# A change to a kernel

A Trainium2 kernel in Tile. Each change is traced through the code before it is run; then its result is given, and at the end why.

## The inputs

From the reference program:

~~~python
D_MODEL = 1024
BATCH = 1
SEQ = 512
DEPTH = 2
HEAD_DIM = 64
ATTN_GROUPS = ((128, 1), (512, 4), (2048, 16))
N_GROUPS = len(ATTN_GROUPS)
HEADS_PER_GROUP = 6
N_ATTN_HEADS = N_GROUPS * HEADS_PER_GROUP
ATTN_WIDTH = N_ATTN_HEADS * HEAD_DIM
ATTN_OUT_WIDTH = HEADS_PER_GROUP * HEAD_DIM
NUM_BUCKETS = 32
MAX_DISTANCE = 2048
RET_HEADS = 4
RET_QK_DIM = 256
RET_V_DIM = 2 * RET_QK_DIM
RET_QK_WIDTH = RET_HEADS * RET_QK_DIM
RET_V_WIDTH = RET_HEADS * RET_V_DIM
RET_CHUNK = 128
ROPE_BASE = 10000.0
D_FF = -(-8 * D_MODEL // (3 * 256)) * 256
ALPHA = (2 * DEPTH) ** 0.25
BETA = (8 * DEPTH) ** -0.25
LN_EPS = 1e-5
GN_EPS = 1e-5
SPLIT_SIZES = (ATTN_WIDTH, ATTN_WIDTH, ATTN_WIDTH,
               RET_QK_WIDTH, RET_QK_WIDTH, RET_V_WIDTH, RET_V_WIDTH,
               D_MODEL, D_MODEL)
IN_COLS = sum(SPLIT_SIZES)
SPLIT_POINTS = tuple(int(v) for v in np.cumsum(SPLIT_SIZES)[:-1])
kernel_name = "hybrid_dilated_attn_retention_deepnorm"
def setup_inputs(seed: int = 0) -> dict:
    key = jax.random.key(seed)
    ks = jax.random.split(key, 14)
    f32 = jnp.float32
    def nrm(k, shape, scale):
        return jax.random.normal(k, shape, f32) * scale
    return {
        "x": nrm(ks[0], (BATCH, SEQ, D_MODEL), 1.0),
        "rel_bias": nrm(ks[1], (NUM_BUCKETS, N_ATTN_HEADS), 0.2),
        "w_in": nrm(ks[2], (DEPTH, D_MODEL, IN_COLS), D_MODEL ** -0.5),
        "b_in": nrm(ks[3], (DEPTH, IN_COLS), 0.02),
        "w_attn_proj": nrm(ks[4], (DEPTH, ATTN_OUT_WIDTH, D_MODEL), BETA * ATTN_OUT_WIDTH ** -0.5),
        "w_ret_proj": nrm(ks[5], (DEPTH, RET_V_WIDTH, D_MODEL), BETA * RET_V_WIDTH ** -0.5),
        "w_out": nrm(ks[6], (DEPTH, D_MODEL, D_MODEL), BETA * D_MODEL ** -0.5),
        "ln1_g": 1.0 + nrm(ks[7], (DEPTH, D_MODEL), 0.02),
        "ln1_b": nrm(ks[8], (DEPTH, D_MODEL), 0.02),
        "w_ffn_gate": nrm(ks[9], (DEPTH, D_MODEL, D_FF), D_MODEL ** -0.5),
        "w_ffn_up": nrm(ks[10], (DEPTH, D_MODEL, D_FF), D_MODEL ** -0.5),
        "w_ffn_down": nrm(ks[11], (DEPTH, D_FF, D_MODEL), BETA * D_FF ** -0.5),
        "ln2_g": 1.0 + nrm(ks[12], (DEPTH, D_MODEL), 0.02),
        "ln2_b": nrm(ks[13], (DEPTH, D_MODEL), 0.02),
    }
def setup_inputs(seed=0):
    import zlib
    import numpy as np
    out = dict(_drawn_inputs(seed))
    spreads = {}
    factors = {'rel_bias': 8.0, 'b_in': 8.0}
    for name, (base, spread) in spreads.items():
        noise = np.random.default_rng([zlib.crc32(name.encode()), seed]).standard_normal(out[name].shape)
        drawn = base * np.exp(spread * noise) if base else spread * noise
        out[name] = __import__('jax').numpy.asarray(drawn.astype(out[name].dtype))
    for name, factor in factors.items():
        out[name] = (out[name] * factor).astype(out[name].dtype)
    return out
~~~

## The kernel

This version passes the check below. Parts that the changes do not touch are left out, as marked.

~~~python
import math
from collections import deque
from contextlib import ExitStack
import numpy as np
import concourse.bass as bass
import concourse.tile as tile
from concourse import mybir
from concourse._compat import with_exitstack
F32 = mybir.dt.float32
F32R = mybir.dt.float32r
AF = mybir.ActivationFunctionType
ALU = mybir.AluOpType
PSUM = bass.MemoryType.PSUM
DRAM = bass.MemoryType.DRAM
P = 128
S = 512
D = 1024
KD = D // P
NI = S // P
DEPTH = 2
HD = 64
HPG = 6
NG = 3
GW = HPG * HD
AW = NG * GW
NB = 32
# ... lines 27 to 29 left out
RV = 512
FF = 2816
COLS = 11648
C_QA, C_KA, C_VA = 0, AW, 2 * AW
# ... lines 34 to 46 left out
def hybrid_kernel(ctx, tc, x, rel_bias, w_in, b_in, w_attn_proj, w_ret_proj, w_out,
# ... lines 48 to 51 left out
    keep = ctx.enter_context(tc.tile_pool(name="keep", bufs=1))
    xop = ctx.enter_context(tc.tile_pool(name="xop", bufs=1))
    rawp = ctx.enter_context(tc.tile_pool(name="rawp", bufs=10))
# ... lines 55 to 61 stand in the diff
    mhalf = keep.tile([P, 1], F32, name="mhalf")
    dve.memset(mhalf, -0.5)
    def mm(ps, a, b, start, stop):
        pe.matmul(ps, lhsT=a, rhs=b, start=start, stop=stop, skip_group_check=True)
# ... lines 66 to 71 left out
    def hilo(src, hi, lo):
        act.copy(out=hi, in_=src)
        dve.tensor_tensor(out=lo, in0=src, in1=hi.bitcast(F32), op=ALU.subtract)
    def raw(name="raw"):
        return rawp.tile([P, 1024], F32, tag="raw", name=name)
    def work(name):
# ... lines 78 to 87 stand in the diff
        t = sm.tile([P, 1], F32, tag="rt", name="rt")
        dve.tensor_scalar(ve, var, EPS, None, op0=ALU.add)
        pool.tensor_tensor(out=y, in0=ve, in1=mhalf, op=ALU.pow)
# ... lines 91 to 94 left out
    side, rate, credit = deque(), [1.0], [0.0]
# ... lines 96 to 101 left out
    def pace(us):
        rate[0], credit[0] = len(side) / us, 0.0
    def drain():
        while side:
# ... lines 106 to 113 stand in the diff
    def operand_tiles():
        return {n: xop.tile([P, 2, 4, 256], F32R, tag=n, name="xo") for n in ANAMES}
    def a_operands(blk, xo, nk=4):
        def put(n, src):
            hilo(src, xo[n][:, 0, :nk], xo[n][:, 1, :nk])
        put("A11", blk["A11"])
        put("A12", blk["A12"])
        s = raw("sch").rearrange("p (k t) -> p k t", k=4)[:, :nk]
        dve.tensor_tensor(out=s, in0=blk["A21"], in1=blk["A22"], op=ALU.subtract)
        put("S1", s)
        dve.tensor_tensor(out=s, in0=s, in1=blk["A11"], op=ALU.subtract)
        put("S2", s)
        dve.tensor_tensor(out=s, in0=s, in1=blk["A12"], op=ALU.add)
        put("S4", s)
        dve.tensor_tensor(out=blk["A21"], in0=blk["A11"], in1=blk["A21"], op=ALU.subtract)
# ... lines 129 to 168 stand in the diff
                ps[c] = psum("ps")
            a = xo[an]
            for q in range(np_):
                for k in range(4):
# ... lines 173 to 184 stand in the diff
            for a in range(2):
                if i in FIRST:
                    ps[c, a] = psum("ps")[:, :n]
                ts_ = slice(a * P, (a + 1) * P)
                for j, ((h, l), k) in enumerate(ks):
                    p_ = ps[c, a]
                    mm(p_, a_[:, 0, j, ts_], h[:, k], i in FIRST and j == 0, False)
# ... lines 192 to 198 stand in the diff
            pass
    def staggered(groups, n=3):
        groups = list(groups)
        for g in groups[:n]:
            next(g)
            next(g)
        for g in groups:
            run(g)
    def block_src(w, k0, nk, c1, c2, n):
        def src(b, u, r):
            half = sum(nk)
            k = k0 + (half if b[1] == "2" else 0) + sum(nk[:u])
            c = c1 if b[2] == "1" else c2
            return [(r, w[:, k:k + nk[u], c:c + n])]
# ... lines 213 to 249 stand in the diff
    bias_r = drp.tile([P, HPG * (L0 + 2 * L1)], F32, name="bias_r")
    v_d = drp.tile([S, AW], F32, name="v_d")
    y_d = drp.tile([RH * NI * P, S], F32, name="y_d")
    g_d = drp.tile([2, KD * P, S], F32, name="g_d")
    spill = drp.tile([S, D], F32, name="spill")
    def bias_vectors():
        tab = sm.tile([NB + 1, NG * HPG], F32, tag="tab", name="tab", bufs=1)
        dve.memset(tab[NB:NB + 1], NEG)
        pool.dma_start(tab[:NB], rel_bias)
        hots = [work("hot") for _ in range(NG)]
        parts = ((0, 0, L0), (1, L0, L1), (2, L0 + L1, L1))
        for g, o, n in parts:
            pool.dma_start(hots[g][:NB + 1, :n], c_hot[:, o:o + n])
        def one(g, o, n):
            hot = hots[g]
            px = psum()
            mm(px[:HPG, :n], tab[:, g * HPG:(g + 1) * HPG], hot[:NB + 1, :n], True, True)
            bv = work("bv")
            dve.tensor_copy(bv[:HPG, :n], px[:HPG, :n])
            pool.dma_start(bias_d[:, o:o + n], bv[:HPG, :n])
        ops = [lambda a=a: one(*a) for a in parts]
        return ops + [lambda: pool.dma_start(bias_r, bias_d.rearrange("h n -> (h n)").partition_broadcast(P))]
    bflat = bias_r[:]
    def toeplitz(h, off, n):
# ... lines 274 to 280 stand in the diff
        def scores(i, od):
            tk = slice(i * P, (i + 1) * P)
            pxs = [psum() for _ in range(2)]
# ... lines 284 to 300 left out
        def turn(i, od):
            pxs, s, j0 = wrk[i, od]
            sT = wk.tile([P, 2, 2 * P], F32, tag="w2", name="sT")
            for hh, px in enumerate(pxs):
                for j in range(j0, 2):
                    pe.transpose(px[:, (2 + j) * P:(3 + j) * P], s[:, hh, j * P:(j + 1) * P], ident)
                act.copy(out=sT[:, hh, j0 * P:], in_=px[:, (2 + j0) * P:])
            wrk[i, od] = (pxs, sT, j0)
        def values(i, od):
# ... lines 310 to 316 stand in the diff
        fa = sm.tile([P, 2, NI, 2], F32, tag="fa", name="fa", bufs=2)
        mb = sm.tile([P, NI, 4], F32, tag="mb", name="mb", bufs=2)
        wb = sm.tile([P, NI, 2], F32, tag="wb", name="wb", bufs=2)
# ... lines 320 to 356 left out
        ops = []
        order = ((0, scores), (2, values), (1, turn)) if hp < 2 else ((1, turn), (0, scores), (1, values))
        for t in range(len(blocks) + 2):
            for lag, f in order:
                if 0 <= t - lag < len(blocks):
                    ops.append(lambda f=f, b=blocks[t - lag]: f(*b))
                elif t >= len(blocks):
                    ops.append(nothing)
            if t == 0:
                ops += [nothing] * 2
# ... lines 367 to 386 stand in the diff
        def plus(o_, i_, b):
            act.activation(out=o_, in_=i_, func=AF.Identity, bias=b)
        heads = [{} for _ in range(RH)]
        lay = ExitStack()
        yap = lay.enter_context(tc.tile_pool(name="yap", bufs=1))
        yaT = yap.tile([P, NG, S], F32, name="yaT")
# ... lines 393 to 397 left out
        def slot(name="op", dt=F32R):
            return opp.tile([P, 2, S], dt, tag="op", name=name)
        def rotary(h):
            cq, ck = C_QR + h * RQ, C_KR + h * RQ
            def src(b, u, r):
                k = 4 if b[1] == "2" else 0
                t = P if b[2] == "2" else 0
                v = r.rearrange("p k (q c) -> p k q c", q=2)
                return [(v[:, :, j], w_l[:, k:k + 4, c + t:c + t + P]) for j, c in enumerate((cq, ck))]
# ... lines 407 to 427 left out
            for j in range(2):
# ... lines 429 to 437 left out
                for t in (t1, t3):
                    o_ = slot("rot")
                    hilo(t, o_[:, 0], o_[:, 1])
# ... lines 441 to 470 stand in the diff
            def left(i, t):
                vr[i] = slot("vr")
                hilo(t, vr[i][:, 0], vr[i][:, 1])
            def gate(i, t):
                if i // 2 not in pairs:
# ... lines 476 to 492 stand in the diff
                px = psum()
                for _ in range(WARM):
                    mm(px, warm[:, :P], warm, True, True)
# ... lines 496 to 519 stand in the diff
                    b = aw.tile([P, 2, 2 * P], F32, tag="bias", name="bias")
                    pool.dma_start(b[:, 0], toeplitz(h, 0, 2 * P))
                    pool.dma_start(b[:, 1, :P], toeplitz(h, L0, P))
                    pool.dma_start(b[:, 1, P:], toeplitz(h, L0 + L1, P))
# ... lines 524 to 535 stand in the diff
            load_bias(0)
            qk = {}
            pairs = [(hp, g) for hp in range(HPG // 2) for g in range(NG)]
# ... lines 539 to 541 left out
                def src(b, u, r):
                    k = 4 if b[1] == "2" else 0
                    c0 = C_KA if b[2] == "2" else C_QA
                    v = r.rearrange("p k (q c) -> p k q c", q=n)
                    return [(v[:, :, j], w_l[:, k:k + 4, c0 + c:c0 + c + P]) for j, c in enumerate(cols)]
# ... lines 547 to 584 left out
            for n, (lo, hi) in enumerate(((0, 2), (2, 4), (4, 6), (6, 8), (8, 9))):
                run(qk_group(pairs[lo:hi]))
                while done < HPG // 2 and hi >= 3 * done + 3:
                    hp = done
                    done += 1
# ... lines 590 to 596 stand in the diff
                    pace((22, 32, 36)[hp])
            side.extend([nothing] * 4 + tail[:1] + [nothing] * 4 + tail[1:2] + [nothing] * 3 + tail[2:])
            pace(42)
# ... lines 600 to 603 left out
            drain()
        with tc.tile_pool(name="ret", bufs=1) as rp:
# ... lines 606 to 621 left out
            def ret_outputs(h):
                ys = {}
                def one(i):
                    po = psum()
                    for j in range(i + 1):
                        sl, o = heads[h]["p"][j], (i - j) * P
                        vr = heads[h]["v"][j]
                        mm3(po, sl[:, 0, o:o + P], sl[:, 1, o:o + P], vr[:, 0], vr[:, 1], j == 0, j == i)
                    st = sm.tile([P, 6], F32, tag="st", name="st")
                    mv = sm.tile([P, 2], F32, tag="mv", name="mv")
# ... lines 632 to 638 stand in the diff
                    px = psum()
                    for t in range(NI):
                        pe.transpose(px[:, t * P:(t + 1) * P], ys[i][:, t * P:(t + 1) * P], ident)
                    o_ = work("yt")
                    act.copy(out=o_, in_=px)
                    nc.sync.dma_start(y_d[h * RV:(h + 1) * RV, i * P:(i + 1) * P].rearrange("(t p) s -> p t s", p=P),
# ... lines 645 to 652 stand in the diff
                    c = (C_GB if b[2] == "2" else C_GA) + d * P
                    return [(r, w_l[:, k:k + 4, c:c + 256])]
                right = Right(src, [(4, 256)])
                s_ = [slot("sg", F32) for _ in range(2)]
                sn = {}
# ... lines 658 to 675 left out
            for h in range(RH):
                if h:
                    pace(18)
# ... lines 679 to 686 stand in the diff
            pace(50)
            for d in range(0, KD, 2):
                run(gate_group(d))
            drain()
# ... lines 691 to 706 stand in the diff
            for n, h, hf in (("A11", 0, 0), ("A12", 1, 0), ("A21", 0, 1), ("A22", 1, 1)):
                t = raw("yr").rearrange("p (k t) -> p k t", k=4)
# ... lines 709 to 725 stand in the diff
                    act.mul(out=v, in_=p2, mul=-1.0)
# ... lines 727 to 735 stand in the diff
            l = wp.tile([P, 1024], F32R, tag="wlo", name="wlo")[:, :NG * 256].rearrange("p (a b) -> p a b", a=NG)
            hilo(rw, h, l)
            for e in range(2):
                cs = slice(e * P, (e + 1) * P)
                ps = psum("ps")
                for t in range(NG):
# ... lines 742 to 785 stand in the diff
                def ev(i, a, ps):
                    t, hf, lead = {1: (a, 0, 1), 2: (a, 0, 0), 5: (2 + a, 1, 1), 6: (a, 1, 1), 3: (a, 1, 0),
                                   7: (2 + a, 1, 0), 4: (2 + a, 0, 1)}[i]
                    o_ = xt[:, t, hf * 512:(hf + 1) * 512]
                    op = ALU.subtract if i in (6, 7) else ALU.add
                    if first and lead:
                        dve.scalar_tensor_tensor(out=o_, in0=o_, scalar=ALPHA, in1=ps, op0=ALU.mult, op1=op)
                    else:
                        dve.tensor_tensor(out=o_, in0=o_, in1=ps, op=op)
                    if last and i in (2, 3, 7, 4):
                        dve.bn_stats(out=stats[t][:, hf], in_=o_)
# ... lines 797 to 812 stand in the diff
                    w = wg_l if b[2] == "2" else wu_l
                    return [(r, w[:, k:k + 4, f * P:f * P + 256])]
                right = Right(src, [(4, 256)])
                sn = {}
                top, bot = ht[:, f:f + 2, :256], ht[:, f:f + 2, 256:]
                def ev(i, a, ps):
# ... lines 819 to 828 left out
                    elif i == 7:
                        dve.tensor_tensor(out=bot, in0=sn[5], in1=p2, op=ALU.subtract)
                        act.activation(out=bot, in_=bot, func=AF.Silu)
# ... lines 832 to 844 stand in the diff
                a, b = slice(f0, f0 + n), slice(f0 + n, f1)
                a_operands({"A11": ht[:, a, :256], "A12": ht[:, b, :256], "A21": ht[:, a, 256:], "A22": ht[:, b, 256:]}, ho, n)
                last = part == len(FPARTS) - 1
# ... lines 848 to 856 stand in the diff
    return np.where(dist < me, dist, np.minimum(large, NB - 1)).astype(np.int32)
def _constants():
# ... lines 859 to 867 left out
    hot = np.zeros((NB + 1, L0 + 2 * L1), np.float32)
# ... lines 869 to 874 left out
    b1 = np.where(rel1 >= 0, bk, NB)
    b2 = np.where((rel1 >= 0) & (rel1 % 4 == 0), bk, NB)
    hot[b0, i0] = 1.0
# ... lines 878 to 883 left out
def kernel(**inputs):
# ... lines 885 to 895 left out
    for name, a in arrays.items():
        args.append(nc.dram_tensor(name, a.shape, mybir.dt.from_np(a.dtype), kind="ExternalInput").ap())
    args.append(nc.dram_tensor("out", (S, D), F32, kind="ExternalOutput").ap())
# ... lines 899 to 902 left out
~~~

## The check

Each version is built for the chip and then run in the instruction-level simulator with its race detector on. The run must end, and the outputs must be finite and agree with the reference within bounds. A version can fail by a data race, a semaphore race, a deadlock, NaN or inf, wrong values, a read of memory that it has not written, or a refusal by the build. The simulator fills memory that was never written with NaN and refuses most reads of bytes that still belong to an earlier tile. Tile gives a tile its slot at its first write; tiles of one tag take their slots in the order in which the code first writes them, while other ready work may be reordered; a deadlock over slots is found when the kernel is built.

## Change 1, to the kernel above

~~~diff
--- before.py
+++ after.py
@@ -55,7 +55,7 @@
     wp = ctx.enter_context(tc.tile_pool(name="wp", bufs=4))
     wk = ctx.enter_context(tc.tile_pool(name="wk", bufs=6))
     sm = ctx.enter_context(tc.tile_pool(name="sm", bufs=4))
-    bcp = ctx.enter_context(tc.tile_pool(name="bcp", bufs=2))
+    bcp = ctx.enter_context(tc.tile_pool(name="bcp", bufs=1))
     drp = ctx.enter_context(tc.tile_pool(name="drp", bufs=1, space=DRAM))
     psm = ctx.enter_context(tc.tile_pool(name="psm", bufs=8, space=PSUM))
     ident = keep.tile([P, P], F32, name="ident")
@@ -78,10 +78,15 @@
         return wk.tile([P, S], F32, tag="w2", name=name)
     def rows(w):
         return w.rearrange("(k p) c -> p k c", p=P)
-    def bcast(src, n):
-        b = bcp.tile([P, S], F32, tag="bc", name="bc")
-        pool.dma_start(b[:, :n], src.partition_broadcast(P))
-        return b[:, :n]
+    def bcast(srcs):
+        b = bcp.tile([P, 1152], F32, tag="bc", name="bc")
+        o, out_ = 0, []
+        for src in srcs:
+            n = src.shape[0]
+            pool.dma_start(b[:, o:o + n], src.partition_broadcast(P))
+            out_.append(b[:, o:o + n])
+            o += n
+        return out_
     def rstd_of(var):
         ve = sm.tile([P, 1], F32, tag="ve", name="ve")
         y = sm.tile([P, 1], F32, tag="ry", name="ry")
@@ -106,8 +111,8 @@
             side.popleft()()
     def nothing():
         pass
-    ORDER = ((1, "A11", "B11"), (2, "A12", "B21"), (5, "S1", "P1"), (6, "S2", "P2"),
-             (3, "S4", "B22"), (7, "S3", "P3"), (4, "A22", "P4"))
+    ORDER = ((1, "A11", "B11"), (2, "A12", "B21"), (5, "S1", "P1"), (3, "S4", "B22"),
+             (6, "S2", "P2"), (7, "S3", "P3"), (4, "A22", "P4"))
     CHAIN = {1: "A", 6: "A", 7: "A", 4: "A", 2: "X", 5: "C", 3: "C"}
     FIRST = (1, 2, 5)
     ANAMES = ("A11", "A12", "S1", "S2", "S4", "S3", "A22")
@@ -129,40 +134,57 @@
         put("S3", blk["A21"])
         put("A22", blk["A22"])
     class Right:
+        HOME = {"P1": "B11", "P2": "B11", "P4": "B11", "P3": "B12"}
+        ADD = {"P1": "B12", "P2": "B22", "P4": "B21", "P3": "B22"}
         def __init__(self, src, shapes):
-            self.shapes = shapes
-            self.t = {}
-            for n in ("B11", "B21", "P1", "B22", "P3"):
-                for u in range(len(shapes)):
-                    r = self.view(raw(), u)
-                    first = {"P1": "B11", "P3": "B12"}.get(n, n)
-                    for sl, ap in src(first, u, r):
+            self.src, self.shapes, self.t = src, shapes, {}
+        def load(self, *names):
+            for n in names:
+                for u in range(len(self.shapes)):
+                    r = self.t[n, u] = self.view(raw(), u)
+                    for sl, ap in self.src(n, u, r):
                         nc.sync.dma_start(sl, ap)
-                    if n in ("P1", "P3"):
-                        for sl, ap in src({"P1": "B12", "P3": "B22"}[n], u, r):
-                            pool.dma_start(sl, ap, accum_op=ALU.add)
-                    self.t[n, u] = r
         def view(self, t, u):
             a, b = self.shapes[u]
             return t[:, :a * b].rearrange("p (a b) -> p a b", a=a)
-        def get(self, n):
-            out_ = []
+        def add(self, n):
             for u in range(len(self.shapes)):
-                src = self.t["P1" if n in ("P2", "P4") else n, u]
-                if n in ("P2", "P4"):
-                    add_(src, self.t["B22" if n == "P2" else "B21", u])
-                h = wp.tile([P, 1024], F32R, tag="whi", name="whi")
-                l = wp.tile([P, 1024], F32R, tag="wlo", name="wlo")
-                h, l = self.view(h, u), self.view(l, u)
-                hilo(src, h, l)
+                r = self.t[self.HOME[n], u]
+                (pool if n in ("P1", "P3") else dve).tensor_tensor(out=r, in0=r, in1=self.t[self.ADD[n], u], op=ALU.add)
+        def high(self, n):
+            out_, todo = [], []
+            for u in range(len(self.shapes)):
+                src = self.t[self.HOME.get(n, n), u]
+                h = self.view(wp.tile([P, 1024], F32R, tag="whi", name="whi"), u)
+                l = self.view(wp.tile([P, 1024], F32R, tag="wlo", name="wlo"), u)
+                act.copy(out=h, in_=src)
+                todo.append((l, src, h))
                 out_.append((h, l))
-            return out_
-    def add_(dst, src):
-        dve.tensor_tensor(out=dst, in0=dst, in1=src, op=ALU.add)
+            def low():
+                for l, src, h in todo:
+                    dve.tensor_tensor(out=l, in0=src, in1=h.bitcast(F32), op=ALU.subtract)
+            return out_, low
+        def operands(self):
+            self.load("B11", "B21")
+            ahead = self.high("B11")
+            for i, (_, _, bn) in enumerate(ORDER):
+                now = ahead
+                now[1]()
+                if bn == "B11":
+                    self.load("B12", "B22")
+                    self.add("P1")
+                elif bn == "B21":
+                    self.add("P3")
+                elif bn == "B22":
+                    self.add("P2")
+                elif bn == "P2":
+                    self.add("P4")
+                if i + 1 < len(ORDER):
+                    ahead = self.high(ORDER[i + 1][2])
+                yield now[0]
     def wide(right, np_, xo, ev):
         ps = {}
-        for i, an, bn in ORDER:
-            (h, l), = right.get(bn)
+        for (i, an, bn), ((h, l),) in zip(ORDER, right.operands()):
             h, l = (v.rearrange("p k (q c) -> p k q c", q=np_) for v in (h, l))
             c = CHAIN[i]
             if i in FIRST:
@@ -173,12 +195,14 @@
                     mm3(ps[c][:, q * 256:(q + 1) * 256], h[:, k, q], l[:, k, q], a[:, 0, k], a[:, 1, k],
                         i in FIRST and q == 0 and k == 0, k == 3)
                     tick(0.36)
-            ev(i, 0, ps[c][:, :np_ * 256])
+            if i != 3:
+                ev(i, 0, ps[c][:, :np_ * 256])
+            if i == 6:
+                ev(3, 0, ps["C"][:, :np_ * 256])
             yield
     def tall(right, n, xo, ev):
         ps = {}
-        for i, an, bn in ORDER:
-            units = right.get(bn)
+        for (i, an, bn), units in zip(ORDER, right.operands()):
             ks = [(u, k) for u in units for k in range(u[0].shape[1])]
             c = CHAIN[i]
             a_ = xo[an]
@@ -192,7 +216,10 @@
                     mm(p_, a_[:, 0, j, ts_], l[:, k], False, False)
                     mm(p_, a_[:, 1, j, ts_], h[:, k], False, j == len(ks) - 1)
                     tick(0.68 * n / 512)
-                ev(i, a, ps[c, a])
+                if i != 3:
+                    ev(i, a, ps[c, a])
+                if i == 6:
+                    ev(3, a, ps["C", a])
             yield
     def run(g):
         for _ in g:
@@ -213,37 +240,42 @@
         return src
     def halves(w, k0, nk, c1, c2, n):
         return Right(block_src(w, k0, nk, c1, c2, n), [(k, n) for k in nk])
-    def to_xo(src, i, xo, cp):
+    def to_xo(src, i, xo, cp, gb=None):
         a = i % 2
         ts_ = slice(a * P, (a + 1) * P)
-        def turned(hf):
+        def turned(hf, v):
             px = psum()
             for d in range(4):
                 pe.transpose(px[:, d * P:(d + 1) * P], src[:, (4 * hf + d) * P:(4 * hf + d + 1) * P], ident)
-            return px.rearrange("p (d t) -> p d t", d=4)
+            px = px.rearrange("p (d t) -> p d t", d=4)
+            if gb is None:
+                act.copy(out=v, in_=px)
+            else:
+                for d in range(4):
+                    act.activation(out=v[:, d], in_=px[:, d], func=AF.Identity, scale=gb[0][:, 4 * hf + d:4 * hf + d + 1],
+                                   bias=gb[1][:, 4 * hf + d:4 * hf + d + 1])
+        def part(name):
+            return work(name).rearrange("p (d t) -> p d t", d=4)
         def put(n, v):
             hilo(v, xo[n][:, 0, :, ts_], xo[n][:, 1, :, ts_])
+        c1, c2 = cp[0][:, :, ts_], cp[1][:, :, ts_]
         if i < 2:
-            for hf, n in ((0, "A11"), (1, "A12")):
-                px = turned(hf)
-                put(n, px)
-                act.copy(out=cp[hf][:, :, ts_], in_=px)
+            for hf, n, v in ((0, "A11", c1), (1, "A12", c2)):
+                turned(hf, v)
+                put(n, v)
         else:
-            c1, c2 = cp[0][:, :, ts_], cp[1][:, :, ts_]
-            v1 = work("xv").rearrange("p (d t) -> p d t", d=4)
-            s = work("xs").rearrange("p (d t) -> p d t", d=4)
-            px = turned(0)
-            act.copy(out=v1, in_=px)
-            px = turned(1)
-            dve.tensor_tensor(out=s, in0=v1, in1=px, op=ALU.subtract)
+            v1, v2, s = part("xv"), part("xw"), part("xs")
+            turned(0, v1)
+            turned(1, v2)
+            dve.tensor_tensor(out=s, in0=v1, in1=v2, op=ALU.subtract)
             put("S1", s)
             dve.tensor_tensor(out=s, in0=s, in1=c1, op=ALU.subtract)
+            pool.tensor_tensor(out=v1, in0=c1, in1=v1, op=ALU.subtract)
             put("S2", s)
-            put("A22", px)
             dve.tensor_tensor(out=s, in0=s, in1=c2, op=ALU.add)
             put("S4", s)
-            dve.tensor_tensor(out=v1, in0=c1, in1=v1, op=ALU.subtract)
             put("S3", v1)
+            put("A22", v2)
     def copies():
         return [raw("xc").rearrange("p (d t) -> p d t", d=4) for _ in range(2)]
     bias_d = drp.tile([HPG, L0 + 2 * L1], F32, name="bias_d")
@@ -274,7 +306,7 @@
         return bass.AP(tensor=bflat.tensor, offset=bflat.offset + h * (L0 + 2 * L1) + off + P - 1,
                        ap=[[HPG * (L0 + 2 * L1) - 1, P], [1, n]])
     def attention_pair(hp, qk, v, yp, bias, yaT):
-        y = yp.tile([P, 2, NI, P], F32, tag="y", name="y")
+        y = yp.tile([P, 2, NI, P], F32, tag="y", name="y", bufs=2)
         nm = sm.tile([P, 2, NI, 2], F32, tag="nm", name="nm", bufs=2)
         ls = sm.tile([P, 2, NI, 2], F32, tag="ls", name="ls", bufs=2)
         wrk = {}
@@ -310,7 +342,7 @@
             pxs, sT, j0 = wrk.pop((i, od))
             for hh, px in enumerate(pxs):
                 cs = slice(hh * HD, (hh + 1) * HD)
-                vs = (v[:, i - 1, 0, cs] if i else None, v[:, i, 0, cs]) if od == 0 else (v[:, i, 1, cs], v[:, i, 2, cs])
+                vs = (v[i - 1][:, 0, cs] if i else None, v[i][:, 0, cs]) if od == 0 else (v[i][:, 1, cs], v[i][:, 2, cs])
                 for j in range(j0, 2):
                     mm(px[:, :HD], sT[:, hh, j * P:(j + 1) * P], vs[j], j == j0, j == 1)
                 dve.tensor_copy(y[:, od, i, hh * HD:(hh + 1) * HD], px[:, :HD])
@@ -367,20 +399,68 @@
         ops.append(swap)
         tail = [weigh, lambda: (scale(0), scale(1)), lambda: place(0), lambda: place(1)]
         return ops, tail
+    def biased(right, n, b1, b2, left, right_done, xo):
+        sn = {}
+        def ev(i, a, ps):
+            if i in (1, 5, 6):
+                s = sn[i, a] = work("sn")[:, :n]
+                dve.tensor_tensor(out=s, in0=ps, in1=b1 if i == 1 else b2,
+                                  op=ALU.subtract if i == 6 else ALU.add)
+            elif i == 2:
+                dve.tensor_tensor(out=sn[1, a], in0=ps, in1=sn[1, a], op=ALU.add)
+                left(a, sn[1, a])
+            elif i == 3:
+                dve.tensor_tensor(out=sn[6, a], in0=ps, in1=sn[6, a], op=ALU.subtract)
+                right_done(a, sn[6, a])
+            elif i == 7:
+                dve.tensor_tensor(out=sn[5, a], in0=sn[5, a], in1=ps, op=ALU.subtract)
+                right_done(2 + a, sn[5, a])
+            elif i == 4:
+                s = work("sn")[:, :n]
+                dve.tensor_tensor(out=s, in0=ps, in1=b1, op=ALU.add)
+                left(2 + a, s)
+        return tall(right, n, xo, ev)
+    VB = 288
+    def values_begin(ly, xo, later):
+        b_l = b_in[ly]
+        bv, = bcast((b_l[C_VA:C_VA + AW],))
+        def group(t):
+            c1, c2 = t * VB, 2 * VB + t * VB
+            def put(c):
+                def f(i, s):
+                    nc.sync.dma_start(v_d[i * P:(i + 1) * P, c:c + VB], s)
+                return f
+            return biased(halves(rows(w_in[ly]), 0, (2, 2), C_VA + c1, C_VA + c2, VB), VB, bv[:, c1:c1 + VB],
+                          bv[:, c2:c2 + VB], put(c1), put(c2), xo)
+        side.extend(later)
+        pace(12)
+        groups = [group(0), group(1)]
+        for g in groups:
+            next(g)
+            next(g)
+        drain()
+        return groups
     xo = operand_tiles()
-    def layer(ly, xo):
+    def layer(ly, xo, va):
         w_l = rows(w_in[ly])
         b_l = b_in[ly]
-        bT = sm.tile([P, COLS // P], F32, tag="bT", name="bT", bufs=1)
+        nb_ = COLS // P
+        bT = sm.tile([P, nb_ + 4 * KD], F32, tag="bT", name="bT", bufs=2)
         bn = sm.tile([P, COLS // P], F32, tag="bn", name="bn", bufs=1)
         b8 = sm.tile([P, 9], F32, tag="b8", name="b8", bufs=1)
-        braw = sm.tile([COLS // P, P], F32, tag="braw", name="braw", bufs=1)
-        pool.dma_start(braw, b_l.rearrange("(a b) -> a b", b=P))
+        braw = sm.tile([nb_ + 4 * KD, P], F32, tag="braw", name="braw", bufs=1)
+        pool.dma_start(braw[:nb_], b_l.rearrange("(a b) -> a b", b=P))
+        norms = [None] * 4
+        for n_, src in enumerate((ln1_g, ln1_b, ln2_g, ln2_b)):
+            o = nb_ + n_ * KD
+            pool.dma_start(braw[o:o + KD], src[ly].rearrange("(a b) -> a b", b=P))
+            norms[n_] = bT[:, o:o + KD]
         def bias_cols():
             px = psum()
-            pe.transpose(px[:, :COLS // P], braw, ident[:COLS // P, :COLS // P])
-            dve.tensor_copy(bT, px[:, :COLS // P])
-            dve.tensor_scalar(bn, bT, -1.0, None, op0=ALU.mult)
+            n = nb_ + 4 * KD
+            pe.transpose(px[:, :n], braw, ident[:n, :n])
+            dve.tensor_copy(bT, px[:, :n])
+            dve.tensor_scalar(bn, bT[:, :nb_], -1.0, None, op0=ALU.mult)
             dve.tensor_scalar(b8, bT[:, :9], HD ** -0.5, None, op0=ALU.mult)
         def col(t, c):
             return t[:, c // P:c // P + 1]
@@ -441,30 +521,9 @@
                     pair.append(o_)
                 rot.append(pair)
             heads[h]["q"], heads[h]["k"] = rot
-        def biased(right, n, b1, b2, left, right_done):
-            sn = {}
-            def ev(i, a, ps):
-                if i in (1, 5, 6):
-                    s = sn[i, a] = work("sn")[:, :n]
-                    dve.tensor_tensor(out=s, in0=ps, in1=b1 if i == 1 else b2,
-                                      op=ALU.subtract if i == 6 else ALU.add)
-                elif i == 2:
-                    dve.tensor_tensor(out=sn[1, a], in0=ps, in1=sn[1, a], op=ALU.add)
-                    left(a, sn[1, a])
-                elif i == 3:
-                    dve.tensor_tensor(out=sn[6, a], in0=ps, in1=sn[6, a], op=ALU.subtract)
-                    right_done(a, sn[6, a])
-                elif i == 7:
-                    dve.tensor_tensor(out=sn[5, a], in0=sn[5, a], in1=ps, op=ALU.subtract)
-                    right_done(2 + a, sn[5, a])
-                elif i == 4:
-                    s = work("sn")[:, :n]
-                    dve.tensor_tensor(out=s, in0=ps, in1=b1, op=ALU.add)
-                    left(2 + a, s)
-            return tall(right, n, xo, ev)
         def ret_values_gates(h):
             cv, cg = C_VR + h * RV, C_GR + h * RV
-            b1, b2 = bcast(b_l[cv:cv + RV], RV), bcast(b_l[cg:cg + RV], RV)
+            b1, b2 = bcast((b_l[cv:cv + RV], b_l[cg:cg + RV]))
             vr = heads[h]["v"] = [None] * NI
             gs = heads[h]["g"] = [None] * NI
             pairs = {}
@@ -476,17 +535,8 @@
                     pairs[i // 2] = slot("gs", F32)
                 gs[i] = pairs[i // 2][:, i % 2]
                 act.activation(out=gs[i], in_=t, func=AF.Silu)
-            yield from biased(halves(w_l, 0, (2, 2), cv, cg, RV), RV, b1, b2, left, gate)
+            yield from biased(halves(w_l, 0, (2, 2), cv, cg, RV), RV, b1, b2, left, gate, xo)
         with tc.tile_pool(name="attn", bufs=1) as ap_, tc.tile_pool(name="attw", bufs=4) as aw:
-            VB = 288
-            def attn_values(t):
-                c1, c2 = C_VA + t * VB, C_VA + 2 * VB + t * VB
-                b1, b2 = bcast(b_l[c1:c1 + VB], VB), bcast(b_l[c2:c2 + VB], VB)
-                def put(c):
-                    def f(i, s):
-                        nc.sync.dma_start(v_d[i * P:(i + 1) * P, c - C_VA:c - C_VA + VB], s)
-                    return f
-                return biased(halves(w_l, 0, (2, 2), c1, c2, VB), VB, b1, b2, put(c1), put(c2))
             if ly == 0:
                 warm = work("warm")
                 dve.memset(warm, 0.0)
@@ -496,24 +546,20 @@
                 nc.sync.dma_start(ident, c_id)
                 xs = [slot("x0", F32) for _ in range(NI)]
                 cp = copies()
+                for i in range(NI):
+                    for hf in range(2):
+                        (nc.sync if i < 2 else act).dma_start(xs[i][:, hf], x[i * P:(i + 1) * P, hf * S:(hf + 1) * S])
                 for i in range(2):
-                    for hf in range(2):
-                        nc.sync.dma_start(xs[i][:, hf], x[i * P:(i + 1) * P, hf * S:(hf + 1) * S])
-                g0 = attn_values(0)
-                for i in range(2, NI):
-                    nc.sync.dma_start(xs[i], x[i * P:(i + 1) * P].rearrange("p (a b) -> p a b", a=2))
-                for i in range(NI):
                     to_xo(xs[i].rearrange("p a b -> p (a b)"), i, xo, cp)
-            else:
-                g0 = attn_values(0)
+                va = values_begin(0, xo, [lambda i=i: to_xo(xs[i].rearrange("p a b -> p (a b)"), i, xo, cp) for i in (2, 3)])
             pool.dma_start(cos, c_cos)
             pool.dma_start(sin, c_sin)
             side.extend([nothing] * 2 + [bias_cols])
             if ly == 0:
                 side.extend(bias_vectors())
             pace(30)
-            run(g0)
-            run(attn_values(1))
+            for g in va:
+                run(g)
             def load_bias(hp):
                 bs = []
                 for h in (2 * hp, 2 * hp + 1):
@@ -524,12 +570,12 @@
                     bs.append(b)
                 bias[hp] = bs
             def load_v(hp):
-                v = ap_.tile([P, NI, NG, P], F32, tag="v", name="v", bufs=2)
-                c = hp * P
-                nc.sync.dma_start(v[:, :, 0], v_d[:, c:c + P].rearrange("(i p) c -> p i c", p=P))
-                for g in (1, 2):
-                    c = g * GW + hp * P
-                    nc.sync.dma_start(v[:, :, g], v_d[:, c:c + P].rearrange("(l r) c -> l r c", r=4))
+                v = [ap_.tile([P, NG, P], F32, tag="v", name="v", bufs=6) for _ in range(NI)]
+                for i in range(NI):
+                    c = hp * P
+                    nc.sync.dma_start(v[i][:, 0], v_d[i * P:(i + 1) * P, c:c + P])
+                    vr = v_d[:, GW:].rearrange("(l r) (g e) -> r l g e", r=4, g=2)[i]
+                    nc.sync.dma_start(v[i][:, 1:], vr[:, :, c:c + P])
                 return v
             drain()
             bias = {}
@@ -590,7 +636,7 @@
                     ops, t_ = attention_pair(hp, [qk[hp, g] for g in range(NG)], load_v(hp), ap_, bias, yaT)
                     if hp + 1 < HPG // 2:
                         ops.insert(17, lambda hp=hp: load_bias(hp + 1))
-                    for at, f in zip((5, 5, 2, 0), reversed(tail)):
+                    for at, f in zip((27, 25, 22, 15), reversed(tail)):
                         ops.insert(at, f)
                     side.extend(ops)
                     tail = t_
@@ -632,7 +678,7 @@
                     dve.bn_stats(out=st, in_=po)
                     dve.bn_aggr(out=mv, in_=st)
                     rs = rstd_of(mv[:, 1:2])
-                    y = ys[i] = rp.tile([P, RV], F32, tag="yb", name="yb", bufs=2)
+                    y = ys[i] = rp.tile([P, RV], F32, tag="yb", name="yb", bufs=4)
                     dve.tensor_scalar(y, po, mv[:, 0:1], rs, op0=ALU.subtract, op1=ALU.mult)
                     pool.tensor_tensor(out=y, in0=y, in1=heads[h]["g"][i], op=ALU.mult)
                 def turn(i):
@@ -645,8 +691,9 @@
                                       o_.rearrange("p (t s) -> p t s", t=NI))
                 ops = [lambda i=i: one(i) for i in range(NI)]
                 tr = [lambda i=i: turn(i) for i in range(NI)]
-                return [ops[0], nothing, ops[1], tr[0], nothing, ops[2], tr[1], nothing, nothing, ops[3], tr[2],
-                        nothing, nothing, nothing, tr[3]]
+                n = [nothing]
+                return ops[:1] + n * 2 + ops[1:2] + n * 2 + ops[2:3] + tr[:1] + n * 2 + ops[3:] + tr[1:2] + n * 3 \
+                    + tr[2:3] + n * 4 + tr[3:]
             def gate_group(d):
                 def src(b, u, r):
                     k = 4 if b[1] == "2" else 0
@@ -679,8 +726,8 @@
                     run(rotary(h))
                     drain()
                     g = ret_values_gates(h)
-                side.extend(ret_scores(h))
-                pace(14 if h == 0 else 26)
+                side.extend([nothing] * (6 if h else 1) + ret_scores(h))
+                pace(14 if h == 0 else 30)
                 run(g)
                 drain()
                 side.extend(ret_outputs(h))
@@ -691,16 +738,16 @@
         mid.close()
         merged = ExitStack()
         mp = merged.enter_context(tc.tile_pool(name="mp", bufs=1))
+        sa = mp.tile([P, KD, S], F32, name="sa")
         sb = mp.tile([P, KD, S], F32, name="sb")
-        sa = mp.tile([P, KD, S], F32, name="sa")
+        ya = mp.tile([P, 2, NG, S], F32R, name="ya")
         r_ = mp.tile([P, KD, S], F32, name="r")
-        ya = mp.tile([P, 2, NG, S], F32R, name="ya")
         for t, b in ((sa, 0), (sb, 1)):
             for hf in range(2):
                 pool.dma_start(t[:, 4 * hf:4 * hf + 4], g_d[b, hf * 512:(hf + 1) * 512].rearrange("(d p) s -> p d s", p=P))
-        hilo(yaT, ya[:, 0], ya[:, 1])
         wa_l, wr_l = rows(w_attn_proj[ly]), rows(w_ret_proj[ly])
         yo = operand_tiles()
+        mo = {}
         y_v = y_d.rearrange("(h t p) s -> p h t s", h=RH, p=P)
         def y_blocks(rr):
             blk = {}
@@ -709,17 +756,31 @@
                 nc.sync.dma_start(t, y_v[:, 2 * rr + h, :, hf * 256:(hf + 1) * 256])
                 blk[n] = t
             return blk
+        def m_part(n):
+            d, t = {"A11": (0, 0), "A12": (4, 0), "A21": (0, 256), "A22": (4, 256)}[n]
+            return sa[:, d:d + 4, t:t + 256]
+        def m_put(n):
+            if not mo:
+                mo.update(operand_tiles())
+            hilo(m_part(n), mo[n][:, 0], mo[n][:, 1])
         def ret_group(rr, e, yo):
             k0 = 8 * rr
             right = halves(wr_l, k0, (4,), e * 256, 512 + e * 256, 256)
             lo, hi = slice(2 * e, 2 * e + 2), slice(4 + 2 * e, 6 + 2 * e)
-            sn = {}
+            done = {2: (lo, 0, "A11"), 3: (hi, 0, "A12"), 7: (hi, 1, ""), 4: (lo, 1, "")}
             def ev(i, a, ps):
                 p2 = ps.rearrange("p (q t) -> p q t", q=2)
                 o = {1: (lo, 0), 2: (lo, 0), 4: (lo, 1), 3: (hi, 0), 6: (hi, 0), 5: (hi, 1), 7: (hi, 1)}[i]
-                v = r_[:, o[0], o[1] * 256:(o[1] + 1) * 256]
+                t_ = slice(o[1] * 256, (o[1] + 1) * 256)
+                v = r_[:, o[0], t_]
                 if rr == 1:
                     dve.tensor_tensor(out=v, in0=v, in1=p2, op=ALU.subtract if i in (6, 7) else ALU.add)
+                    if i in done:
+                        d = done[i][0]
+                        dve.tensor_tensor(out=v, in0=v, in1=sb[:, d, t_], op=ALU.mult)
+                        dve.tensor_tensor(out=sa[:, d, t_], in0=sa[:, d, t_], in1=v, op=ALU.add)
+                        if e == 1 and done[i][2]:
+                            m_put(done[i][2])
                 elif i in (1, 5, 4):
                     act.copy(out=v, in_=p2)
                 elif i == 6:
@@ -727,9 +788,7 @@
                 else:
                     dve.tensor_tensor(out=v, in0=v, in1=p2, op=ALU.subtract if i == 7 else ALU.add)
             return wide(right, 2, yo, ev)
-        blk = y_blocks(0)
-        a_operands(blk, yo)
-        for dp in range(KD // 2):
+        def attn_proj(dp):
             rw = raw("wa")[:, :NG * 256].rearrange("p (a b) -> p a b", a=NG)
             nc.sync.dma_start(rw, wa_l[:, :, dp * 256:(dp + 1) * 256])
             h = wp.tile([P, 1024], F32R, tag="whi", name="whi")[:, :NG * 256].rearrange("p (a b) -> p a b", a=NG)
@@ -742,44 +801,57 @@
                     mm3(ps, h[:, t, cs], l[:, t, cs], ya[:, 0, t], ya[:, 1, t], t == 0, t == NG - 1)
                 v = sa[:, 2 * dp + e]
                 dve.tensor_tensor(out=v, in0=v, in1=ps, op=ALU.mult)
-        for rr in range(2):
-            if rr:
-                yo = operand_tiles()
-                a_operands(blk, yo)
-            for e in range(2):
-                run(ret_group(rr, e, yo))
-                if rr == 0 and e == 0:
-                    blk = y_blocks(1)
-                if rr == 1:
-                    for d0 in (2 * e, 4 + 2 * e):
-                        for d in (d0, d0 + 1):
-                            pool.tensor_tensor(out=sb[:, d], in0=sb[:, d], in1=r_[:, d], op=ALU.mult)
-                            dve.tensor_tensor(out=sa[:, d], in0=sa[:, d], in1=sb[:, d], op=ALU.add)
-        mo = operand_tiles()
-        a_operands({"A11": sa[:, :4, :256], "A12": sa[:, 4:, :256], "A21": sa[:, :4, 256:], "A22": sa[:, 4:, 256:]}, mo)
+        blk = y_blocks(0)
+        a_operands(blk, yo)
+        run(ret_group(0, 0, yo))
+        for t in range(NG):
+            hilo(yaT[:, t], ya[:, 0, t], ya[:, 1, t])
+        blk = y_blocks(1)
+        run(ret_group(0, 1, yo))
+        for dp in range(KD // 2):
+            attn_proj(dp)
+        yo = operand_tiles()
+        a_operands(blk, yo)
+        for e in range(2):
+            run(ret_group(1, e, yo))
+        s_ = raw("sch").rearrange("p (k t) -> p k t", k=4)
+        dve.tensor_tensor(out=s_, in0=m_part("A21"), in1=m_part("A22"), op=ALU.subtract)
+        def s_put(n, v):
+            hilo(v, mo[n][:, 0], mo[n][:, 1])
+        s_put("S1", s_)
+        dve.tensor_tensor(out=s_, in0=s_, in1=m_part("A11"), op=ALU.subtract)
+        s_put("S2", s_)
+        dve.tensor_tensor(out=s_, in0=s_, in1=m_part("A12"), op=ALU.add)
+        s_put("S4", s_)
+        v = m_part("A21")
+        pool.tensor_tensor(out=v, in0=m_part("A11"), in1=v, op=ALU.subtract)
+        s_put("S3", v)
+        m_put("A22")
         merged.close()
         lay.close()
         with tc.tile_pool(name="fin", bufs=1) as fp:
+            ht = fp.tile([P, FF // P, S], F32, name="ht")
+            fp.tile([P, S], F32, name="gap")
+            g_, b_ = (fp.tile([P, D], F32, name=n) for n in ("lng", "lnb"))
             xt = fp.tile([P, NI, D], F32, name="xtok")
             res = x if ly == 0 else spill
             pool.dma_start(xt, res.rearrange("(i p) d -> p i d", p=P))
             stats = [fp.tile([P, 2, 6], F32, tag=f"stats{i}", name="stats") for i in range(NI)]
             def ln_par(gsrc, bsrc):
-                g_ = fp.tile([P, D], F32, tag="lng", name="lng")
-                b_ = fp.tile([P, D], F32, tag="lnb", name="lnb")
                 pool.dma_start(g_, gsrc.partition_broadcast(P))
                 pool.dma_start(b_, bsrc.partition_broadcast(P))
-                return g_, b_
-            def norm(i, g_, b_, dst=None):
-                xi = xt[:, i]
+            def norm(i):
                 mv = sm.tile([P, 2], F32, tag="mv", name="mv")
+                nb = sm.tile([P, 1], F32, tag="nb", name="nb")
                 dve.bn_aggr(out=mv, in_=stats[i])
                 rs = rstd_of(mv[:, 1:2])
-                dve.scalar_tensor_tensor(out=xi, in0=xi, scalar=mv[:, 0:1], in1=g_, op0=ALU.subtract, op1=ALU.mult)
-                n = D if dst is None else D // 2
+                dve.scalar_tensor_tensor(out=nb, in0=mv[:, 0:1], scalar=-1.0, in1=rs, op0=ALU.mult, op1=ALU.mult)
+                act.activation(out=xt[:, i], in_=xt[:, i], func=AF.Identity, scale=rs, bias=nb)
+            def whole(i, eng, dst=None, n=D):
                 for c in range(0, D, n):
-                    o_ = xi[:, c:c + n]
-                    dve.scalar_tensor_tensor(out=o_, in0=o_, scalar=rs, in1=b_[:, c:c + n], op0=ALU.mult, op1=ALU.add)
+                    o_ = xt[:, i, c:c + n]
+                    eng.tensor_tensor(out=o_, in0=o_, in1=g_[:, c:c + n], op=ALU.mult)
+                    eng.tensor_tensor(out=o_, in0=o_, in1=b_[:, c:c + n], op=ALU.add)
                     if dst is not None:
                         nc.sync.dma_start(dst[:, c:c + n], o_)
             def residual(first, last, done):
@@ -797,16 +869,16 @@
                     if last and i in (3, 4):
                         done(t)
                 return ev
-            g_, b_ = ln_par(ln1_g[ly], ln1_b[ly])
+            ln_par(ln1_g[ly], ln1_b[ly])
             xo1 = operand_tiles()
             cp1 = copies()
             def mixed(i):
-                norm(i, g_, b_)
-                to_xo(xt[:, i], i, xo1, cp1)
+                norm(i)
+                side.extend([nothing] * (6 if i % 2 == 0 else 1))
+                side.append(lambda: to_xo(xt[:, i], i, xo1, cp1, norms[:2]))
+                pace(10)
             run(tall(halves(rows(w_out[ly]), 0, (2, 2), 0, 512, 512), 512, mo, residual(True, True, mixed)))
-            g2, b2 = ln_par(ln2_g[ly], ln2_b[ly])
             wg_l, wu_l, wd_l = rows(w_ffn_gate[ly]), rows(w_ffn_up[ly]), rows(w_ffn_down[ly])
-            ht = fp.tile([P, FF // P, S], F32, name="ht")
             def ffn_group(f):
                 def src(b, u, r):
                     k = 4 if b[1] == "2" else 0
@@ -832,13 +904,28 @@
                     else:
                         dve.tensor_tensor(out=bot, in0=bot, in1=p2, op=ALU.mult)
                 return wide(right, 2, xo1, ev)
-            staggered((ffn_group(f) for f in range(0, FF // P, 2)), 3)
+            groups = [ffn_group(f) for f in range(0, FF // P, 2)]
+            for g in groups[:3]:
+                next(g)
+                next(g)
+            drain()
+            for i in range(NI):
+                whole(i, pool)
+            for n, g in enumerate(groups):
+                run(g)
+            ln_par(ln2_g[ly], ln2_b[ly])
             final = ly == DEPTH - 1
+            later = []
             def ended(i):
-                norm(i, g2, b2, out[i * P:(i + 1) * P] if final else None)
-                if not final:
-                    pool.dma_start(spill[i * P:(i + 1) * P], xt[:, i])
-                    to_xo(xt[:, i], i, xo2, cp2)
+                norm(i)
+                if final:
+                    whole(i, dve, out[i * P:(i + 1) * P], D // 2)
+                elif i < 2:
+                    side.extend([nothing] * (1 if i else 6))
+                    side.append(lambda: to_xo(xt[:, i], i, xo2, cp2, norms[2:]))
+                    pace(10)
+                else:
+                    later.append(lambda: to_xo(xt[:, i], i, xo2, cp2, norms[2:]))
             for part, (f0, f1) in enumerate(FPARTS):
                 n = (f1 - f0) // 2
                 ho = operand_tiles()
@@ -848,9 +935,16 @@
                 if last and not final:
                     xo2, cp2 = operand_tiles(), copies()
                 run(tall(halves(wd_l, f0, (2, n - 2), 0, 512, 512), 512, ho, residual(part == 0, last, ended)))
-            return None if final else xo2
+            if final:
+                return None, None
+            va2 = values_begin(ly + 1, xo2, [nothing] * 7 + later[:1] + [nothing] + later[1:])
+            for i in range(NI):
+                whole(i, pool)
+                pool.dma_start(spill[i * P:(i + 1) * P], xt[:, i])
+            return xo2, va2
+    va = None
     for ly in range(DEPTH):
-        xo = layer(ly, xo)
+        xo, va = layer(ly, xo, va)
 def _bucket(dist):
     me = NB // 2
     large = me + (np.log(np.maximum(dist, me) / me) / np.log(MAXD / me) * (NB - me)).astype(np.int32)
~~~

### Trace

**Step 1. The hunks.**
- `bcp` goes to one buffer; `bcast` takes a list into one `[P, 1152]` tile.
- `ORDER` puts product 3 ahead of 6. Chains unchanged.
- `Right` is rewritten: four loads B11, B21, B12, B22 with on-chip adds replace five raw tiles and accumulating DMAs. `high` is issued one product ahead. Tags `raw`, `whi`, `wlo`.
- `wide` and `tall` hold `ev(3)` until after `ev(6)`.
- `to_xo` evacuates PSUM by ACT, optionally with gain and bias columns; new `work` tile.
- `y` gets `bufs=2`; `v` becomes four tiles with `bufs=6`.
- `biased` moves out; `values_begin` starts two value groups interleaved.
- `bT` and `braw` gain 32 columns or rows for norm parameters.
- Layer-0 start-up, `load_v`, tail offsets and paces change.
- The merge is reordered (`m_put`, `s_put`, `attn_proj`).
- `fin`: `ht`, `gap`, `g_`, `b_` order; `norm` and `whole` are split; the FFN stagger is written out; `values_begin` is called for the next layer.

**Step 2. bcast.** `values_begin` asks for `AW` = 3 * 384 = 1152 columns; `ret_values_gates` asks for 512 + 512 = 1024. Both fit. The per-partition size goes from 2 * 2048 to 4608 bytes, 512 more. One buffer makes the next `bcast` wait for the last reader, which is earlier work. No fault in this hunk.

**Step 3. ORDER and the held ev(3).** Is chain C read at the right sum? Product 5 opens C and `ev(5)` reads it; product 3 then adds to it, and nothing else is in C. `ev(6, a)` precedes `ev(3, a)` in both functions, so `sn[6, a]` exists when `biased` subtracts it from the product-3 sum. For each `a`, the order of the ev calls is the old one, 1, 2, 5, 6, 3, 7, 4.

**Step 4. Values of Right.** `add("P1")` makes B11 + B12 in B11's tile after `now[1]()` has read B11. `add("P3")` makes B12 + B22 in B12's tile, after P1 has read B12. P2 adds B22 to P1, and P4 adds B21 to P2. The old `get` built P2 and P4 the same way from P1. The GpSimd adds have SBUF operands only, and the PSUM page bars that engine only from PSUM. Values agree.

**Step 5. How long does each raw tile live now?** Per unit, B11's tile is home of P1, P2 and P4, so its last reader is the low part of P4, product 7 of 7. B21's tile is read at `add("P4")`. B12's lives until P3's low part. B22's tile lives until its own high and low and `add("P2")`, at the fourth product. So none of the four can be released in the first two products. Previously B11's raw tile had no reader after its hi/lo split, because P1 had a tile of its own.

**Step 6. Raw demand in values_begin, layer 0.** `rawp` has `bufs=10`, a line before the first hunk and unchanged; `raw` keeps its one tag. `cp = copies()` is first written by `to_xo` for i = 0 and 1: two tiles, read again by the side items for i = 2 and 3.

`halves(rows(w_in[ly]), 0, (2, 2), ...)` gives `shapes` with two units, so each name takes two raw tiles. First `next` of group 0: `self.load("B11", "B21")` takes four, then, with `bn == "B11"`, `self.load("B12", "B22")` takes four more. Total 2 + 8 = 10: every slot is held. Second `next` of group 0: `add("P3")`, `high("P1")`. It loads nothing and, by step 5, frees nothing.

First `next` of group 1: `load("B11", "B21")` wants four more. The side items for `to_xo` 2 and 3 do not depend on group 1, so they can run and free the two `cp` slots. B11's two units then get slots; B21's two units do not. B12 and B22, behind them, do not either.

**Step 7. Can group 0 go on and release a slot?** Reordering lets other ready work run, so group 0's third product may be considered. It uses P1's `whi` and `wlo`, already made, so its matmuls can run. Every release of a group-0 raw tile, though, needs `high("B22")` or a later one: B22's tile waits for its own copy and `add("P2")`; B12's waits for P3's copy; B21's waits for `add("P4")`; B11's waits for P4.

`high("B22")` writes new `whi` tiles. In the code's order these come after group 1's, because the loop
`for g in groups: next(g); next(g)`
finishes both groups' first two products before `run(g)` continues group 0. Tiles of one tag are first written in code order. The next `whi` in line is therefore group 1's B21, whose `act.copy` reads a raw tile that has no slot.

Could `add("P2")` run ahead of the copy and free B22? It writes P1's tile, but B22's tile still has the copy as a reader, so it stays held.

**Step 8. The cycle.** Group 1's B21 raw tile needs a group-0 raw tile released. That needs group 0's `high("B22")`. That needs its `whi` tile to follow group 1's B21 `whi`, which needs group 1's B21 raw tile. The cycle is closed and does not depend on timing: 2 + 8 + 8 against 10, or 8 + 8 after `cp` is gone, with no release possible between.

**Step 9. The same shape in the FFN.** With one unit, three groups each take four raw tiles in their first `next`: 12 against 10, even with `cp1` released. Group 2 gets B11 and B21 but not B12 and B22; its `high("P1")` waits for `add("P1")`, and group 0's `high("B22")` queues behind that in `whi`. This is a second cycle of the same kind. The old code had the same triple stagger, but a B11 raw tile came free after its split, enough for the third group's B11 and B21.

**Step 10. Other places, briefly.** `braw` has 91 + 32 = 123 rows, within 128, and `bT` is written before `norms` is read in the FFN part. `later` lambdas bind `i` as a parameter of `ended`. `m_put` fills A11 and A12 at e == 1 only, when the e == 0 and e == 1 halves of that part of `sa` are final. `gap` is never written or read. The space total of `attn` and `fin` cannot be formed from the printed lines.

**Step 11. Weighing.** The arithmetic rewrites hold in what is printed. The raw-slot cycle in `values_begin` is met first, certain on every schedule, and slot deadlocks are found at the build. The forecast is a deadlock over `raw` and `whi`, with the FFN stagger a second instance.

Verdict before the run: it deadlocks (chance of passing: 4 in 100).

### Result

The version deadlocked.

~~~text
DeadlockException: Deadlock detected!
Tile bc_2813 (needed by I-2814, InstDMACopy from kernel.py::86) is waiting for a slot of tag 'bc' (without tag= or offset=, a tile's tag is its name) of pool 'bcp' (bufs=1); all of that tag's slots are held by bc_177.
Tile braw_11803 (needed by I-11804, InstDMACopy from kernel.py::452) is waiting for a slot of tag 'braw' (without tag= or offset=, a tile's tag is its name) of pool 'sm' (bufs=1); all of that tag's slots are held by braw_100.
Tile raw_310 (needed by I-311, InstDMACopy from kernel.py::146) is waiting for a slot of tag 'raw' (without tag= or offset=, a tile's tag is its name) of pool 'rawp' (bufs=10); all of that tag's slots are held by raw_179, raw_181, raw_183, raw_185, raw_195, raw_197, raw_199, raw_201, xc_135, xc_136.
If the tiles on a line above must be live at the same time, raise bufs= for their tag or give some of them another tag.
  line 993, in kernel: with tile.TileContext(nc) as tc:
~~~

## Trying a fix

Steps 5 to 9 found it: raw_310 is group 1's first load, xc_135 and xc_136 are cp, the other eight holders group 0's. bc_2813 and braw_11803 merely queue behind. A repair must start only as many groups as ten slots carry.

~~~diff
--- before.py
+++ after.py
@@ -433,8 +433,9 @@
             return biased(halves(rows(w_in[ly]), 0, (2, 2), C_VA + c1, C_VA + c2, VB), VB, bv[:, c1:c1 + VB],
                           bv[:, c2:c2 + VB], put(c1), put(c2), xo)
+        drain()
         side.extend(later)
         pace(12)
         groups = [group(0), group(1)]
-        for g in groups:
+        for g in groups[:1]:
             next(g)
             next(g)
@@ -558,5 +559,5 @@
             if ly == 0:
                 side.extend(bias_vectors())
-            pace(30)
+            pace(12)
             for g in va:
                 run(g)
@@ -906,5 +907,5 @@
                 return wide(right, 2, xo1, ev)
             groups = [ffn_group(f) for f in range(0, FF // P, 2)]
-            for g in groups[:3]:
+            for g in groups[:2]:
                 next(g)
                 next(g)
~~~

The values start then holds 2 + 8 raw tiles, the FFN start 2 + 4 + 4, both exactly 10, with no added space. drain() keeps a pending to_xo ahead of its readers. pace(12) releases the three hot tiles sooner from the six w2 slots that they share with the sn tiles. A second slot cycle in w2 or PSUM, the new v tiles or left-out pacing lines remain the risk; passing is somewhat likelier than not. Chance of passing: 56 in 100.

The patched version passed the check.

The run confirms that the version that starts one value group and two FFN groups has no slot cycle left; the patched version was not run on a chip. The patch cures it, giving up the second value group's and third FFN group's early start. "must start only as many groups" is too strong: later loads or more slots could serve. `drain()` and `pace(12)` rest partly on left-out lines and were not tested alone. `staggered` keeps `n=3`; its call that the diff shows is removed.

## Why change 1 failed

The deciding rule is that a slot is released only after its tile's last access, read or write, and that tiles of one tag get their first writes in code order. It comes from how Tile orders first writes and gives out slots. Before the change, `run(g0)` ended before `run(attn_values(1))` began, and P1 had a tile of its own, which freed B11's after its split.

On a chip. The build stops while the instructions are being ordered, so no program exists and nothing reaches a chip.

The trace in hindsight. Steps 5 to 8 decided it. Step 6 is false in "free the two `cp` slots. B11's two units then get slots": the message holds both `xc` tiles, so group 1's first load, likely the one named, already waits. Step 7 is false in "`whi` and `wlo`, already made": `low` writes P1's `wlo` at group 0's third resume, after group 1's in code order. Its "the next `whi` in line is therefore group 1's B21" is false too: the next in line is the `whi` of group 1's B11, whose raw tile has no slot. The cycle stands, and 8 + 8 exceeds 10 even without `xc`. Step 9's FFN cycle was never reached by a run of its own; the patched version removes it by starting two groups. Step 6 guessed at the timing of the left-out `tick`.

To carry over. When a change lengthens the life of tiles, or starts more generators before finishing one, count every tile still live per unit at the point where the next generator loads, including tiles of other names under the same tag, against `bufs`. A count above `bufs` deadlocks only if every release that the load needs waits for work behind that load.
